# A change to a kernel

A Trainium2 kernel in raw Bass. Each change is traced through the code before it is run; then its result is given, and at the end why.

## The inputs

From the reference program:

~~~python
D_MODEL = 1024
BATCH = 1
SEQ = 256
DEPTH = 1
HEAD_DIM = 64
D_MIX = D_MODEL
MOBA_HEADS = 8
MOBA_BLOCK = 256
MOBA_TOPK = 3
DIFF_HEADS = 4
DIFF_V_DIM = 2 * HEAD_DIM
Q_BLOCK = 128
MOBA_W = MOBA_HEADS * HEAD_DIM
DIFF_QK_W = DIFF_HEADS * 2 * HEAD_DIM
DIFF_V_W = DIFF_HEADS * DIFF_V_DIM
PROJ_COLS = 3 * MOBA_W + 2 * DIFF_QK_W + DIFF_V_W
SPLITS = (MOBA_W, 2 * MOBA_W, 3 * MOBA_W, 3 * MOBA_W + DIFF_QK_W, 3 * MOBA_W + 2 * DIFF_QK_W)
PEER_HEADS = 8
PEER_N_KEYS = 128
PEER_N_EXPERTS = PEER_N_KEYS * PEER_N_KEYS
PEER_D_QUERY = 256
PEER_D_HALF = PEER_D_QUERY // 2
PEER_TOPK = 16
PEER_CHUNK = 128
RMS_EPS = 1e-6
kernel_name = 'hybrid_moba_diffattn_peer_layer'
_drawn_inputs = setup_inputs
def setup_inputs(seed: int = 0) -> dict:
    key = jax.random.key(seed)
    ks = jax.random.split(key, 13)
    f32 = jnp.float32
    def nrm(k, shape, scale):
        return jax.random.normal(k, shape, f32) * scale
    def gain(k, shape):
        return 1.0 + 0.02 * jax.random.normal(k, shape, f32)
    return {
        'x': nrm(ks[0], (BATCH, SEQ, D_MODEL), 1.0),
        'norm1_g': gain(ks[1], (DEPTH, D_MODEL)),
        'w_in': nrm(ks[2], (DEPTH, D_MODEL, PROJ_COLS), D_MODEL ** -0.5),
        'moba_qk_norm_g': gain(ks[3], (DEPTH, 2, HEAD_DIM)),
        'diff_qk_norm_g': gain(ks[4], (DEPTH, 2, HEAD_DIM)),
        'diff_lambda': nrm(ks[5], (DEPTH, 4, HEAD_DIM), 0.1),
        'diff_subln_g': gain(ks[6], (DEPTH, DIFF_V_DIM)),
        'w_out': nrm(ks[7], (DEPTH, D_MIX, D_MODEL), D_MIX ** -0.5),
        'norm2_g': gain(ks[8], (DEPTH, D_MODEL)),
        'peer_w_query': nrm(ks[9], (DEPTH, D_MODEL, PEER_HEADS * PEER_D_QUERY), D_MODEL ** -0.5),
        'peer_sub_keys': nrm(ks[10], (DEPTH, PEER_HEADS, 2, PEER_N_KEYS, PEER_D_HALF), PEER_D_HALF ** -0.5),
        'peer_u': nrm(ks[11], (DEPTH, PEER_N_EXPERTS, D_MODEL), D_MODEL ** -0.5),
        'peer_v': nrm(ks[12], (DEPTH, PEER_N_EXPERTS, D_MODEL), 0.3),
    }
def setup_inputs(seed=0):
    import zlib
    import numpy as np
    out = dict(_drawn_inputs(seed))
    spreads = {}
    factors = {'moba_qk_norm_g': 5.768, 'diff_qk_norm_g': 3.136, 'diff_subln_g': 3.366, 'norm2_g': 3.195}
    for name, (base, spread) in spreads.items():
        noise = np.random.default_rng([zlib.crc32(name.encode()), seed]).standard_normal(out[name].shape)
        drawn = base * np.exp(spread * noise) if base else spread * noise
        out[name] = __import__('jax').numpy.asarray(drawn.astype(out[name].dtype))
    for name, factor in factors.items():
        out[name] = (out[name] * factor).astype(out[name].dtype)
    return out
~~~

## The kernel

This version passes the check below. Parts that the changes do not touch are left out, as marked.

~~~python
import math
from contextlib import ExitStack
import concourse.bass as bass
from concourse import mybir
F32 = mybir.dt.float32
F32R = mybir.dt.float32r
U32 = mybir.dt.uint32
BF16 = mybir.dt.bfloat16
ALU = mybir.AluOpType
ACT = mybir.ActivationFunctionType
AX = mybir.AxisListType
P = 128
SEQ = 256
D = 1024
HALVES = SEQ // P
KD = D // P
HEAD = 64
MOBA_HEADS = 8
DIFF_HEADS = 4
COLS = 512
TOPK = 16
PEER_HEADS = 8
N_KEYS = 128
SLOTS = PEER_HEADS * TOPK
HP = PEER_HEADS * 2
TILES = N_KEYS
EPS = 1e-6
LAM_INIT = 0.8 - 0.6 * math.exp(-0.3 * 0)
MASKED = -1.0e30
REMOVED = -3.0e38
W_LOADS = 4
W_PARTS = 3
CHUNK = 4 * COLS
PROJ_CHUNKS = 12
W_CHUNKS = PROJ_CHUNKS + 4 + 8
TAIL_TILES = 4
GATE_TILES = 16
LAG = TAIL_TILES + GATE_TILES
assert LAG % 4 == 0 and TILES % 4 == 0
CAND_ROWS = 17
BLOCK_ORDER = [3, 4, 5, 0, 1, 2]
QK_TURN = {0: 0, 1: 1, 3: 2, 4: 3}
QK_TENSOR = [2, 3, 0, 1]
INSTANCES = MOBA_HEADS + 2 * DIFF_HEADS
MIXES = MOBA_HEADS + DIFF_HEADS
TOK_STEP = 8
GROUP = 2
G1, G2, GQK, GSUB = 0, 8, 16, 20
N_GAINS = 21
def layer(nc, x, norm1_g, w_in, moba_g, diff_g, diff_lambda, subln_g, w_out, norm2_g, w_query, sub_keys,
          peer_u, peer_v, out):
    keep = ExitStack()
    base = (nc.sbuf_base + 31) // 32 * 32
    class Region:
        def __init__(self, at):
            self.at = at
        def put(self, name, shape, dt=F32):
            t = nc.alloc_sbuf_tensor_at(name, shape, dt, offset=self.at)
            size = 2 if dt == BF16 else 4
            for n in shape[1:]:
                size *= n
            self.at += (size + 31) // 32 * 32
            return t
    whole = Region(base)
    ident = whole.put("ident", [P, P])
    gains = whole.put("gains", [P, N_GAINS])
    routes = whole.put("routes", [P, 5, SEQ], BF16)
    xn_hi = whole.put("xn_hi", [P, KD, SEQ], F32R)
    xn_lo = whole.put("xn_lo", [P, KD, SEQ], F32R)
    stream_at = whole.at
    u_raw = whole.put("u_raw", [P, 2, D])
    v_raw = whole.put("v_raw", [P, 2, D])
    ut_hi_at = whole.at
    ut_hi = whole.put("ut_hi", [P, 2, KD, P], F32R)
    ut_lo = whole.put("ut_lo", [P, 2, KD, P], F32R)
    h_out = whole.put("h_out", [P, 2, SEQ])
    h_in = whole.put("h_in", [P, 2, SEQ])
    split_at = whole.at
    act_hi = whole.put("act_hi", [P, 2, SEQ], F32R)
    act_lo = whole.put("act_lo", [P, 2, SEQ], F32R)
    v_hi = whole.put("v_hi", [P, 2, D], F32R)
    v_lo = whole.put("v_lo", [P, 2, D], F32R)
    whole.at += 2048
    arena_at = whole.at
    gate_m = whole.put("gate_m", [P, SEQ, N_KEYS])
    over = Region(split_at)
    hot = over.put("hot", [P, 2, 2, N_KEYS, TOK_STEP], BF16)
    gated1 = over.put("gated1", [P, 2, 3, N_KEYS, TOK_STEP], BF16)
    key_no = over.put("key_no", [P, N_KEYS, TOK_STEP], BF16)
    assert over.at <= arena_at
    over = Region(ut_hi_at)
    ut_plain = over.put("ut_plain", [P, 2, KD, P])
    over = Region(split_at)
    qT = over.put("qT", [P, 2, SEQ])
    over = Region(arena_at)
    w_raw = over.put("w_raw", [P, W_LOADS, CHUNK])
    w_hi = over.put("w_hi", [P, W_PARTS, 4, COLS], F32R)
    under_feat = Region(over.at)
    qk_raw = under_feat.put("qk_raw", [P, HALVES, COLS])
    squares = under_feat.put("squares", [P, 2, COLS])
    featT = over.put("featT", [P, KD, SEQ])
    skT = over.put("skT", [P, HP, N_KEYS])
    routing_at = over.at
    bias_t = over.put("bias_t", [P, MOBA_HEADS, 3 * P])
    v_sb = over.put("v_sb", [P, 2, HALVES, COLS])
    x_sb = over.put("x_sb", [P, HALVES, D])
# ... lines 107 to 114 left out
    for name, n in (("ssq", 2), ("ms", 2), ("sd", 2), ("rstd", 2), ("dots", 2), ("edots", 2), ("lam", 2),
                    ("qk_ss", 64), ("qk_ms", 64), ("qk_sd", 64), ("qk_rs", 64), ("nmax", 32), ("sums", 32),
                    ("rsum", 32), ("rlam", 8), ("d_ss", 8), ("d_ms", 8), ("d_sd", 8), ("d_rs", 8),
                    ("ssq2", 4), ("ms2", 2), ("sd2", 2), ("rstd2", 2), ("ssq2s", 2), ("unused", 2)):
        tiny[name] = over.put("t_" + name, [P, n])
    assert over.at <= arena_at + 4 * SEQ * N_KEYS
    over = Region(stream_at)
    qkT = over.put("qkT", [P, 4, 4, SEQ])
    normed = over.put("normed", [P, 2, COLS])
    expd = over.put("expd", [P, 4, 3 * P])
    mixed = over.put("mixed", [P, 2, 3 * P])
    w_lo = over.put("w_lo", [P, W_PARTS, 4, COLS], F32R)
    assert over.at <= arena_at
    over = Region(routing_at)
    scores = over.put("scores", [P, HALVES, HP, N_KEYS])
    key_val = over.put("key_val", [P, HALVES, HP, TOPK])
    key_idx = over.put("key_idx", [P, HALVES, HP, TOPK], U32)
    cand = over.put("cand", [P, 2, HALVES, CAND_ROWS * 8])
    best = over.put("best", [P, HALVES, PEER_HEADS, TOPK])
    pos = over.put("pos", [P, HALVES, PEER_HEADS, TOPK], U32)
    key_idb = over.put("key_idb", [P, 2, 2, TOPK, HALVES, GROUP], BF16)
    pos_u = over.put("pos_u", [P, 2, TOPK, HALVES, GROUP], U32)
    pos_b = over.put("pos_b", [P, 3, TOPK, HALVES, GROUP], BF16)
    match = over.put("match", [P, 2, 2, TOPK, HALVES * GROUP * TOPK], BF16)
    iota16 = over.put("iota16", [P, TOPK, HALVES * GROUP * TOPK], BF16)
# ... lines 140 to 144 left out
    with keep:
        h_spill = nc.dram_tensor("h_spill", (TILES, P, SEQ), F32, kind="Internal").ap()
        ps = [keep.enter_context(nc.psum_tensor(f"bank{i}", [P, COLS], F32)) for i in range(8)]
        def sem(name):
            return keep.enter_context(nc.semaphore(name))
# ... lines 150 to 152 left out
        sk_loaded = sem("sk_loaded")
        w_loaded = [sem(f"w_loaded{i}") for i in range(W_LOADS)]
        u_loaded = [sem(f"u_loaded{i}") for i in range(2)]
        v_loaded = [sem(f"v_loaded{i}") for i in range(2)]
# ... lines 157 to 172 left out
        feat_ready = [sem("feat_ready_even"), sem("feat_ready_odd")]
        w_hi_done = sem("w_hi_done")
        w_lo_done = sem("w_lo_done")
        proj_done = sem("proj_done")
        w_used = sem("w_used")
# ... lines 178 to 207 left out
        x2_done = sem("x2_done")
# ... lines 209 to 212 left out
        xn_lo_done = sem("xn_lo_done")
        query_done = sem("query_done")
        query_ready = sem("query_ready")
        scores_done = sem("scores_done")
# ... lines 217 to 242 left out
        def need(eng, s, value):
            if not isinstance(value, int) or value > 0:
                eng.wait_ge(s, value)
        def w_source(j):
            if j >= PROJ_CHUNKS + 4:
                c = j - PROJ_CHUNKS - 4
                return w_query[0, :, c * 256:(c + 1) * 256].rearrange("(k p) n -> p k n", p=P)
            w, kh = divmod(j, 2)
            m, c = (w_in, BLOCK_ORDER[w]) if w < 6 else (w_out, w - 6)
            if w >= 6:
                kh = 1 - kh
            return m[0, kh * COLS:(kh + 1) * COLS, c * COLS:(c + 1) * COLS].rearrange("(k p) n -> p k n", p=P)
        def instance(n):
            if n < MOBA_HEADS:
                return 0, 1, n // 2, HEAD * (n % 2), n
            i, j = divmod(n - MOBA_HEADS, 2)
            return 2, 3, i, HEAD * j, 2 * i + 1
        def normalise(eng, q):
            eng.tensor_tensor(normed[:, q % 2, :].rearrange("p (h d) -> p h d", d=HEAD),
                              qk_raw[:, q % 2, :].rearrange("p (h d) -> p h d", d=HEAD),
                              tiny["qk_rs"][:, 8 * q:8 * q + 8].unsqueeze(2).to_broadcast([P, 8, HEAD]), ALU.mult)\
               .then_inc(normed_ready, 1)
# ... lines 265 to 279 left out
        def group_bank(w, h):
            return h + 2 if w == 0 else h
        def tail_bank(s):
            return 2 if s == TAIL_TILES - 1 else 2 + s % 2
        first_v = TILES - LAG
        def v_slot(q):
            if q < 2:
                return v_raw[:, q, :], v_hi[:, q, :], v_lo[:, q, :]
            return (u_raw[:, q - 2, :], ut_hi[:, q - 2, :, :].rearrange("p k n -> p (k n)"),
                    ut_lo[:, q - 2, :, :].rearrange("p k n -> p (k n)"))
        def v_arrival(q, e4):
            if q < 2:
                return v_loaded[q], e4 * 16 + (first_v // 2 * 16 + 16)
            return vx_loaded[q - 2], e4 * 16 + 16
        block = keep.enter_context(nc.Block())
        @block.sync
        def _(sp):
            for h in range(HALVES):
                sp.dma_start(x_sb[:, h, :], x[0, h * P:(h + 1) * P, :]).then_inc(x_loaded[h], 16)
            for j in range(W_CHUNKS):
                if j >= W_LOADS:
                    sp.wait_ge(w_lo_done if j - W_LOADS < PROJ_CHUNKS + 4 else w_used, j - W_LOADS + 1)
                n = 4 if j < PROJ_CHUNKS + 4 else KD
                sp.dma_start(w_raw[:, j % W_LOADS, :].rearrange("p (k n) -> p k n", k=n), w_source(j))\
                  .then_inc(w_loaded[j % W_LOADS], 16)
                if j == 0:
                    rows = [(G1, KD, norm1_g[0].rearrange("(r c) -> r c", c=P)), (G2, KD, norm2_g[0].rearrange("(r c) -> r c", c=P)),
# ... lines 307 to 316 left out
            def load_u(t, p, held=True):
                if held:
                    sp.wait_ge(ut_done, 2 * t - 2)
                sp.dma_start(u_raw[:, p, :], peer_u[0, bass.ds(t * P, P), :]).then_inc(u_loaded[p], 16)
            def load_v(t, p, held=True):
                if held:
                    sp.wait_ge(v_lo_done, t - 1)
                sp.dma_start(v_raw[:, p, :], peer_v[0, bass.ds(t * P, P), :]).then_inc(v_loaded[p], 16)
            def store_h(t, p):
                sp.wait_ge(gelu_done, t + 1)
                sp.dma_start(h_spill[bass.ds(t, 1), :, :].rearrange("a p c -> (a p) c"), h_out[:, p, :])\
                  .then_inc(h_stored[p], 16)
            def load_h(t, p, held=True):
                if held:
                    sp.wait_ge(act_lo_done, t - 1)
                sp.wait_ge(h_stored[p], (t - p) * 8 + 16)
                sp.dma_start(h_in[:, p, :], h_spill[bass.ds(t, 1), :, :].rearrange("a p c -> (a p) c"))\
                  .then_inc(h_loaded[p], 16)
            sp.wait_ge(w_used, PROJ_CHUNKS + 4)
            load_u(0, 0, False)
            load_u(1, 1, False)
# ... lines 338 to 410 left out
            def link(ins):
                links[0] += 1
                ins.then_inc(pool_link, 1)
                pool.wait_ge(pool_link, links[0])
# ... lines 415 to 417 left out
                resolve(pool, link, q)
                pool.sem_inc(resolved, 1)
        @block.scalar
        def _(act):
            act.wait_ge(ident_ready, 1)
            act.activation(tiny["unused"][:, :], ident[:, 0:2], ACT.Sqrt)
            for h in range(HALVES):
                act.wait_ge(x_loaded[h], 16)
                act.activation(scaled[:, h, :], x_sb[:, h, :], ACT.Square, accum_out=tiny["ssq"][:, h:h + 1])\
                   .then_inc(ssq_done, 1)
            def w_upper(j):
                act.wait_ge(w_loaded[j % W_LOADS], 16 * (j // W_LOADS + 1))
                need(act, w_used, j - W_PARTS + 1)
                act.activation(w_hi[:, j % W_PARTS, :, :].rearrange("p k n -> p (k n)"), w_raw[:, j % W_LOADS, :], ACT.Copy)\
                   .then_inc(w_hi_done, 1)
            act.wait_ge(ms_ready, 1)
            act.activation(tiny["sd"][:, :], tiny["ms"][:, :], ACT.Sqrt).then_inc(sd_ready, 1)
            def feat_upper(at, pair, bank, gain):
                act.wait_ge(feat_done, at)
                for i in range(2):
                    k = 2 * pair + i
                    ins = act.activation(xn_hi[:, k, :], ps[bank][:, i * SEQ:(i + 1) * SEQ], ACT.Copy,
                                         scale=gain(k))
                ins.then_inc(xn_hi_done, 1)
            w_upper(0)
            act.wait_ge(gainsT_done, 1)
            act.activation(gains[:, :], ps[0][:, 0:N_GAINS], ACT.Copy).then_inc(gains_ready, 1)
# ... lines 445 to 450 left out
            for pair in range(4):
                feat_upper(pair + 1, pair, 4 + pair, lambda k: gains[:, G1 + k:G1 + k + 1])
            w_upper(1)
            def group_copies(w):
                for h in range(HALVES):
                    if h == 0:
                        act.wait_ge(proj_done, w + 1)
                    else:
                        act.wait_ge(w_used, 2 * w + 2)
                    if w in QK_TURN:
                        need(act, normed_ready, 2 * QK_TURN[w] + h - 1)
                        to = qk_raw[:, h, :]
                    else:
                        to = v_sb[:, 1 - w // 3, h, :]
                    act.activation(to, ps[group_bank(w, h)][:, :], ACT.Copy).then_inc(copied, 1)
            def qkT_evac(q, bank):
                b, h = QK_TENSOR[q // 2], q % 2
                act.wait_ge(qkT_done, q + 1)
                act.activation(qkT[:, b, :, h * P:(h + 1) * P], ps[bank][:, :].rearrange("p (b t) -> p b t", b=4),
                               ACT.Copy, scale=gains[:, GQK + b:GQK + b + 1]).then_inc(qkT_ready, 1)
            def skT_evac(j, bank):
                act.wait_ge(skT_done, j + 1)
                act.activation(skT[:, 4 * j:4 * j + 4, :], ps[bank][:, :].rearrange("p (a n) -> p a n", a=4), ACT.Copy)\
                   .then_inc(skT_ready, 1)
            def exponentials(n, slot, row):
                for h, lo, hi in ((0, 0, P), (1, P, 3 * P)):
                    c = h * INSTANCES + n
                    ins = act.activation(expd[:, slot, lo:hi], logits[:, row, lo:hi], ACT.Exp,
                                         bias=tiny["nmax"][:, c:c + 1], accum_out=tiny["sums"][:, c:c + 1])
                return ins
            def d_exps(i):
                for j in range(2):
                    act.wait_ge(d_nmax_ready, 2 * i + j + 1)
                    need(act, mixed_ready, i - 1)
                    exponentials(MOBA_HEADS + 2 * i + j, 2 * (i % 2) + j, j).then_inc(d_exp_done, 1)
            def d_probs_evac(i):
                act.wait_ge(d_probsT_done, i + 1)
                need(act, d_heads_done, i - 1)
                act.activation(probsT[:, i % 2, :], ps[5][:, 0:3 * P], ACT.Copy).then_inc(d_probsT_ready, 1)
            for j in range(PROJ_CHUNKS):
# ... lines 491 to 517 left out
                if turn is not None:
                    cols = slice(16 * turn, 16 * turn + 16)
                    act.wait_ge(qk_ms_ready, turn + 1)
                    act.activation(tiny["qk_sd"][:, cols], tiny["qk_ms"][:, cols], ACT.Sqrt).then_inc(qk_sd_ready, 1)
                if j == PROJ_CHUNKS - 1:
                    act.wait_ge(d_ms_ready, 1)
# ... lines 524 to 537 left out
            def mix_upper(at, pair):
                act.wait_ge(feat_done, at)
                act.activation(xn_hi[:, 2 * pair:2 * pair + 2, :].rearrange("p k t -> p (k t)"), ps[pair][:, :], ACT.Copy,
                               scale=1.0 if pair < 2 else gains[:, GSUB:GSUB + 1]).then_inc(xn_hi_done, 1)
            mix_upper(5, 2)
            mix_upper(6, 3)
            def exps(n):
                act.wait_ge(nmax_ready, n + 1)
                need(act, probsT_done, n - 3)
                exponentials(n, n % 4, n % 2).then_inc(exp_done, 1)
            def probs_evac(m):
                act.wait_ge(probsT_done, m + 1)
                need(act, heads_done, m - 1)
                act.activation(probsT[:, m % 2, :], ps[2 + m % 2][:, 0:3 * P], ACT.Copy).then_inc(probsT_ready, 1)
            exps(0)
            for m in range(MOBA_HEADS):
# ... lines 554 to 556 left out
                if m == 1:
                    w_upper(14)
            for pair in (0, 1):
                mix_upper(6 + pair + 1, pair)
            w_upper(15)
            act.activation(tiny["unused"][:, :], tiny["sd"][:, :], ACT.Sqrt)
            for h in range(HALVES):
                for c in range(2):
                    act.wait_ge(x2_done, 2 * h + c + 1)
                    act.activation(scaled[:, h, c * COLS:(c + 1) * COLS], ps[4 + 2 * h + c][:, :], ACT.Square,
                                   accum_out=tiny["ssq2"][:, 2 * h + c:2 * h + c + 1]).then_inc(ssq_done, 1)
                act.wait_ge(ms_ready, h + 2)
                act.activation(tiny["sd2"][:, h:h + 1], tiny["ms2"][:, h:h + 1], ACT.Sqrt).then_inc(sd_ready, 1)
            act.wait_ge(rstd2_ready, 2)
            act.activation(scaled[:, 1, COLS:D], ps[7][:, :], ACT.Copy, scale=tiny["rstd2"][:, 1:2]).then_inc(x2_scaled, 1)
            for pair in (0, 2):
                act.wait_ge(feat_done, 8 + pair + 1)
                for k in (2 * pair, 2 * pair + 1):
                    ins = act.activation(featT[:, k, :], ps[(pair + 2) % 4][:, (k % 2) * SEQ:(k % 2 + 1) * SEQ], ACT.Copy,
                                         scale=gains[:, G2 + k:G2 + k + 1])
                ins.then_inc(feat_ready[0], 1)
            for pair in range(4):
                act.wait_ge(feat_ready[pair % 2], pair // 2 + 1)
                act.activation(xn_hi[:, 2 * pair:2 * pair + 2, :], featT[:, 2 * pair:2 * pair + 2, :], ACT.Copy)\
                   .then_inc(xn_hi_done, 1)
            def scores_evac(hp):
                act.wait_ge(scores_done, hp + 1)
                act.activation(scores[:, :, hp, :], ps[hp % 2][:, 0:SEQ].rearrange("p (h n) -> p h n", h=2), ACT.Copy)\
                   .then_inc(scores_ready, 1)
            for hp in range(HP):
                act.wait_ge(query_done, hp + 1)
                if hp >= 2:
                    act.wait_ge(scores_done, hp - 1)
                act.activation(qT[:, hp % 2, :], ps[2 + hp % 2][:, 0:SEQ], ACT.Copy).then_inc(query_ready, 1)
                if hp == 0:
                    scores_evac(0)
                elif hp > 1:
                    scores_evac(hp - 1)
            scores_evac(HP - 1)
            def ut_split_half(t, p, b):
                need(act, ut_done, 2 * t + (b + 1))
                if b == 0:
                    need(act, h_done, t - 1)
                act.activation(ut_hi[:, p, 4 * b:4 * b + 4, :].rearrange("p a b -> p (a b)"), ps[b][:, :], ACT.Copy)\
                   .then_inc(ut_hi_done, 1)
            def ut_split(t, p):
                ut_split_half(t, p, 0)
                ut_split_half(t, p, 1)
            def gelu(t, p, bank):
                need(act, h_done, t + 1)
                need(act, h_stored[p], (t - p) * 8)
                act.activation(h_out[:, p, :], ps[bank][:, 0:SEQ], ACT.Gelu).then_inc(gelu_done, 1)
            def v_split(t, p):
                need(act, act_done, t + 1)
                need(act, v_used, t - 1)
                act.activation(act_hi[:, p, :], h_in[:, p, :], ACT.Copy).then_inc(act_hi_done, 1)
                need(act, v_loaded[p], (t - p) * 8 + 16)
                act.activation(v_hi[:, p, :], v_raw[:, p, :], ACT.Copy).then_inc(v_hi_done, 1)
            def ut_copy(t, p):
                for b in range(2):
                    need(act, ut_done, 2 * t + (b + 1))
                    if b == 0:
                        need(act, h_done, t - 1)
                    act.activation(ut_plain[:, p, 4 * b:4 * b + 4, :].rearrange("p a b -> p (a b)"), ps[b][:, :], ACT.Copy)\
                       .then_inc(ut_hi_done, 1)
            ut_copy(0, 0)
            for s in range(TAIL_TILES):
                t = s + 1
                if t < TAIL_TILES:
                    ut_copy(t, t % 2)
                else:
                    ut_split(t, t % 2)
                gelu(s, s % 2, tail_bank(s))
# ... lines 630 to 632 left out
            def gate_evac(i, n):
                act.wait_ge(gate_done, 4 * i + (n + 1))
                act.activation(gate_m[:, bass.ds(i * 16 + 4 * n, 4), :].rearrange("p a b -> p (a b)"), ps[3][:, :],
                               ACT.Copy).then_inc(gate_ready, 1)
            def gate_step(i, p, first):
                s = i + TAIL_TILES
                ut_split_half(s + 1, 1 - p, 0)
                if not first:
                    gate_evac(i - 1, 2)
                ut_split_half(s + 1, 1 - p, 1)
                if not first:
                    gate_evac(i - 1, 3)
                gate_evac(i, 0)
                gelu(s, p, 2)
                gate_evac(i, 1)
# ... lines 648 to 672 left out
            def last_v_split(q, e4):
                t = e4 * 4 + (first_v + q)
                raw, hi, _ = v_slot(q)
                act.wait_ge(*v_arrival(q, e4))
                if isinstance(e4, int):
                    act.wait_ge(v_used, t - 1)
                else:
                    act.wait_ge(v_used, t - 3)
                act.activation(hi, raw, ACT.Copy).then_inc(v_hi_done, 1)
                act.wait_ge(act_done, t + 1)
                act.wait_ge(v_used, t - 1)
                act.activation(act_hi[:, q % 2, :], h_in[:, q % 2, :], ACT.Copy).then_inc(act_hi_done, 1)
# ... lines 685 to 698 left out
        def _(dve):
            steps = [0]
            def mark(ins):
                steps[0] += 1
                ins.then_inc(dve_step, 1)
                return steps[0]
            def link(ins):
                dve.wait_ge(dve_step, mark(ins))
            dve.wait_ge(ssq_done, 2)
            dve.tensor_scalar(tiny["ms"][:, :], tiny["ssq"][:, :], 1.0 / D, EPS, ALU.mult, ALU.add).then_inc(ms_ready, 1)
            dve.wait_ge(sd_ready, 1)
            link(dve.reciprocal(tiny["rstd"][:, :], tiny["sd"][:, :]))
            for h in range(HALVES):
                dve.tensor_scalar(scaled[:, h, :], x_sb[:, h, :], tiny["rstd"][:, h:h + 1], None, ALU.mult)\
                   .then_inc(scaled_ready, 1)
            def w_rest(j):
                dve.wait_ge(w_hi_done, j + 1)
                dve.tensor_tensor(w_lo[:, j % W_PARTS, :, :].rearrange("p k n -> p (k n)"), w_raw[:, j % W_LOADS, :],
                                  w_hi[:, j % W_PARTS, :, :].rearrange("p k n -> p (k n)").bitcast(F32), ALU.subtract)\
                   .then_inc(w_lo_done, 1)
            def feat_rest(at, pair, bank, gain):
                dve.wait_ge(xn_hi_done, at)
                for i in range(2):
                    k = 2 * pair + i
                    src, hi = ps[bank][:, i * SEQ:(i + 1) * SEQ], xn_hi[:, k, :].bitcast(F32)
                    ins = dve.scalar_tensor_tensor(xn_lo[:, k, :], src, gain(k), hi, ALU.mult, ALU.subtract)
                ins.then_inc(xn_lo_done, 1)
            w_rest(0)
            for pair in range(4):
                feat_rest(pair + 1, pair, 4 + pair, lambda k: gains[:, G1 + k:G1 + k + 1])
            w_rest(1)
            dve.wait_ge(lam_loaded, 16)
            for i in range(2):
# ... lines 732 to 735 left out
            def bias_and_max(n, bank, row):
                table = instance(n)[4]
                link(dve.tensor_tensor(logits[:, row, :], ps[bank][:, 0:3 * P], bias_t[:, table, :], ALU.add))
                for h, lo, hi in ((0, 0, P), (1, P, 3 * P)):
                    c = h * INSTANCES + n
                    ins = dve.tensor_reduce(tiny["nmax"][:, c:c + 1], logits[:, row, lo:hi], AX.X, ALU.max, negate=True)
                return ins
            def d_bias_and_max(i):
                for j in range(2):
                    dve.wait_ge(d_logits_done, 2 * i + j + 1)
                    need(dve, d_exp_done, 2 * (i - 1) + j + 1)
                    bias_and_max(MOBA_HEADS + 2 * i + j, 2 + j, j).then_inc(d_nmax_ready, 1)
# ... lines 748 to 816 left out
            def mix_rest(at, pair):
                dve.wait_ge(xn_hi_done, at)
                lo = xn_lo[:, 2 * pair:2 * pair + 2, :].rearrange("p k t -> p (k t)")
                hi = xn_hi[:, 2 * pair:2 * pair + 2, :].rearrange("p k t -> p (k t)").bitcast(F32)
                if pair < 2:
                    ins = dve.tensor_tensor(lo, ps[pair][:, :], hi, ALU.subtract)
                else:
                    ins = dve.scalar_tensor_tensor(lo, ps[pair][:, :], gains[:, GSUB:GSUB + 1], hi, ALU.mult, ALU.subtract)
                ins.then_inc(xn_lo_done, 1)
            for n in range(MOBA_HEADS):
                dve.wait_ge(logits_done, n + 1)
# ... lines 828 to 832 left out
                if n == 3:
                    w_rest(14)
            dve.wait_ge(exp_done, MOBA_HEADS)
            for h in range(HALVES):
# ... lines 837 to 846 left out
            for pair in (0, 1):
                mix_rest(6 + pair + 1, pair)
            w_rest(15)
            for h in range(HALVES):
                dve.wait_ge(ssq_done, 2 + 2 * h + 2)
                link(dve.tensor_tensor(tiny["ssq2s"][:, h:h + 1], tiny["ssq2"][:, 2 * h:2 * h + 1],
                                       tiny["ssq2"][:, 2 * h + 1:2 * h + 2], ALU.add))
                dve.tensor_scalar(tiny["ms2"][:, h:h + 1], tiny["ssq2s"][:, h:h + 1], 1.0 / D, EPS, ALU.mult, ALU.add)\
                   .then_inc(ms_ready, 1)
                dve.wait_ge(sd_ready, h + 2)
                dve.reciprocal(tiny["rstd2"][:, h:h + 1], tiny["sd2"][:, h:h + 1]).then_inc(rstd2_ready, 1)
                dve.wait_ge(rstd2_ready, h + 1)
                for c in range(2 - h):
                    dve.tensor_scalar(scaled[:, h, c * COLS:(c + 1) * COLS], ps[4 + 2 * h + c][:, :],
                                      tiny["rstd2"][:, h:h + 1], None, ALU.mult).then_inc(x2_scaled, 1)
            for pair in (1, 3):
                dve.wait_ge(feat_done, 8 + pair + 1)
                for k in (2 * pair, 2 * pair + 1):
                    ins = dve.tensor_scalar(featT[:, k, :], ps[(pair + 2) % 4][:, (k % 2) * SEQ:(k % 2 + 1) * SEQ],
                                            gains[:, G2 + k:G2 + k + 1], None, ALU.mult)
                ins.then_inc(feat_ready[1], 1)
            for pair in range(4):
                dve.wait_ge(xn_hi_done, 8 + pair + 1)
                dve.tensor_tensor(xn_lo[:, 2 * pair:2 * pair + 2, :], featT[:, 2 * pair:2 * pair + 2, :],
                                  xn_hi[:, 2 * pair:2 * pair + 2, :].bitcast(F32), ALU.subtract).then_inc(xn_lo_done, 1)
            def top_keys(hp):
                dve.wait_ge(scores_ready, hp + 1)
                at = [0, 0]
                for r in range(2):
                    val = [key_val[:, h, hp, 8 * r:8 * r + 8] for h in range(HALVES)]
                    for h in range(HALVES):
                        if r:
                            dve.wait_ge(dve_step, at[h])
                        at[h] = mark(dve.max(val[h], scores[:, h, hp, :]))
                    for h in range(HALVES):
                        dve.wait_ge(dve_step, at[h])
                        last = mark(dve.max_index(key_idx[:, h, hp, 8 * r:8 * r + 8], val[h], scores[:, h, hp, :]))
                        if r == 0:
                            at[h] = mark(dve.match_replace(scores[:, h, hp, :], val[h], scores[:, h, hp, :], REMOVED))
                return at[1], last
            def top_candidates(i, values_at):
                dve.wait_ge(dve_step, values_at)
                v1, v2 = key_val[:, :, 2 * i, :], key_val[:, :, 2 * i + 1, :]
                mark(dve.tensor_tensor(cand[:, i % 2, :, 0:TOPK], v1[:, :, 0:1].to_broadcast([P, HALVES, TOPK]), v2, ALU.add))
                grid = [P, HALVES, TOPK - 1, 8]
                link(dve.tensor_tensor(cand[:, i % 2, :, TOPK:].rearrange("p h (a b) -> p h a b", b=8),
                                       v1[:, :, 1:].unsqueeze(3).to_broadcast(grid),
                                       v2[:, :, 0:8].unsqueeze(2).to_broadcast(grid), ALU.add))
                at = [0, 0]
                for r in range(2):
                    top = slice(8 * r, 8 * r + 8)
                    for h in range(HALVES):
                        if r:
                            dve.wait_ge(dve_step, at[h])
                        at[h] = mark(dve.max(best[:, h, i, top], cand[:, i % 2, h, :]))
                    for h in range(HALVES):
                        dve.wait_ge(dve_step, at[h])
                        last = mark(dve.max_index(pos[:, h, i, top], best[:, h, i, top], cand[:, i % 2, h, :]))
                        if r == 0:
                            at[h] = mark(dve.match_replace(cand[:, i % 2, h, :], best[:, h, i, top], cand[:, i % 2, h, :],
                                                           REMOVED))
                return last
            def places(q):
                heads = slice(GROUP * q, GROUP * q + GROUP)
                need(dve, resolved, q - 1)
                for a in range(2):
# ... lines 913 to 922 left out
                link(dve.tensor_scalar(add, row, 1.0, 8.0, ALU.is_equal, ALU.mult))
                link(dve.tensor_tensor(b_of, place, add, ALU.add))
                slots = HALVES * GROUP * TOPK
                dve.tensor_tensor(match[:, q % 2, :, :, :],
                                  pos_b[:, 0:2, :, :, :].rearrange("p a s h g -> p a (s h g)").unsqueeze(2)
                                  .to_broadcast([P, 2, TOPK, slots]),
                                  iota16[:, :, :].unsqueeze(1).to_broadcast([P, 2, TOPK, slots]), ALU.is_equal)\
                   .then_inc(places_ready, 1)
                dve.wait_ge(places_ready, q + 1)
            dve.wait_ge(iota_ready, 2)
            for hp in range(HP):
                values_at, last = top_keys(hp)
                if hp % 2:
                    last = top_candidates(hp // 2, values_at)
                if hp % (2 * GROUP) == 2 * GROUP - 1:
                    dve.wait_ge(dve_step, last)
                    places(hp // (2 * GROUP))
            wide = [P, HALVES, PEER_HEADS, TOPK]
            dve.tensor_tensor(gexp[:, :, :, :], best[:, :, :, :], best[:, :, :, 0:1].to_broadcast(wide), ALU.subtract)\
               .then_inc(gexp_in, 1)
            resolve(dve, link, PEER_HEADS // GROUP - 1)
            dve.wait_ge(gexp_done, 1)
            link(dve.tensor_reduce(gsum[:, 0, :, :], gexp[:, :, :, :], AX.X, ALU.add))
            link(dve.reciprocal(gsum[:, 1, :, :], gsum[:, 0, :, :]))
            for h in range(HALVES):
# ... lines 948 to 950 left out
            def ut_rest_half(t, p, b):
                need(dve, ut_hi_done, 2 * t + (b + 1))
                if b == 0:
                    need(dve, h_done, t - 1)
                dve.tensor_tensor(ut_lo[:, p, 4 * b:4 * b + 4, :].rearrange("p a b -> p (a b)"), ps[b][:, :],
                                  ut_hi[:, p, 4 * b:4 * b + 4, :].rearrange("p a b -> p (a b)").bitcast(F32),
                                  ALU.subtract).then_inc(ut_lo_done, 1)
            def ut_rest(t, p):
                ut_rest_half(t, p, 0)
                ut_rest_half(t, p, 1)
# ... lines 961 to 971 left out
            def hot_rows(i, p, b, first):
                if not first:
                    dve.wait_ge(gate_done, 4 * i + (2 * b - 2))
                cols = bass.ds(i * 16 + b * TOK_STEP, TOK_STEP)
                def rows(a, n):
                    return routes[:, a:a + n, cols].unsqueeze(2).to_broadcast([P, n, N_KEYS, TOK_STEP])
                dve.tensor_tensor(hot[:, b, :, :, :], key_no[:, :, :].unsqueeze(1).to_broadcast([P, 2, N_KEYS, TOK_STEP]),
                                  rows(0, 2), ALU.is_equal).then_inc(hot_ready, 1)
                t = i + (TAIL_TILES + 1)
                if not first:
# ... lines 982 to 985 left out
                dve.tensor_tensor(gated1[:, b, :, :, :],
                                  hot[:, b, 0, :, :].unsqueeze(1).to_broadcast([P, 3, N_KEYS, TOK_STEP]),
                                  rows(2, 3), ALU.mult).then_inc(hot_ready, 1)
                if first and b:
                    ut_rest_half(t, p, 1)
            def gate_step(i, p, first):
                for b in range(2):
                    hot_rows(i, 1 - p, b, first)
# ... lines 994 to 998 left out
            def gated(t, p):
                need(dve, h_loaded[p], (t - p) * 8 + 16)
                dve.tensor_tensor(h_in[:, p, :], h_in[:, p, :],
                                  gate_m[:, :, bass.ds(t, 1)].rearrange("p c a -> p (c a)"), ALU.mult).then_inc(act_done, 1)
            def v_rest(t, p):
                need(dve, act_hi_done, t + 1)
                need(dve, v_used, t - 1)
                dve.tensor_tensor(act_lo[:, p, :], h_in[:, p, :], act_hi[:, p, :].bitcast(F32), ALU.subtract)\
                   .then_inc(act_lo_done, 1)
                need(dve, v_hi_done, t + 1)
                dve.tensor_tensor(v_lo[:, p, :], v_raw[:, p, :], v_hi[:, p, :].bitcast(F32), ALU.subtract)\
                   .then_inc(v_lo_done, 1)
# ... lines 1011 to 1030 left out
            def last_v_rest(q, e4):
                t = e4 * 4 + (first_v + q)
                raw, hi, lo = v_slot(q)
                gated(t, q % 2)
                dve.wait_ge(v_hi_done, t + 1)
                dve.tensor_tensor(lo, raw, hi.bitcast(F32), ALU.subtract).then_inc(v_lo_done, 1)
                dve.wait_ge(act_hi_done, t + 1)
                dve.tensor_tensor(act_lo[:, q % 2, :], h_in[:, q % 2, :], act_hi[:, q % 2, :].bitcast(F32), ALU.subtract)\
                   .then_inc(act_lo_done, 1)
# ... lines 1040 to 1047 left out
        def _(pe):
            mm = pe.matmul
            pe.wait_ge(ident_ready, 1)
            def feat_transposes(pair, bank):
                for i in range(2):
                    k = 2 * pair + i
                    for h in range(HALVES):
                        ins = pe.transpose(ps[bank][:, i * SEQ + h * P:i * SEQ + (h + 1) * P],
                                           scaled[:, h, k * P:(k + 1) * P], ident[:, :])
                ins.then_inc(feat_done, 1)
# ... lines 1058 to 1063 left out
            def chunk_products(j, kh, h, bank, start, stop, ks=range(4)):
                for k in ks:
                    for n, (a, b) in enumerate(((xn_hi, w_hi), (xn_hi, w_lo), (xn_lo, w_hi))):
                        ins = mm(ps[bank][:, :], a[:, 4 * kh + k, h * P:(h + 1) * P], b[:, j % W_PARTS, k, :],
                                 start=start and k == 0 and n == 0, stop=stop and k == 3 and n == 2)
                return ins
            def qk_transposes(q, bank):
                pe.wait_ge(normed_ready, q + 1)
                for b in range(4):
                    ins = pe.transpose(ps[bank][:, b * P:(b + 1) * P], normed[:, q % 2, b * P:(b + 1) * P], ident[:, :])
                ins.then_inc(qkT_done, 1)
            def key_transposes(j, bank):
                for i in range(4):
                    ins = pe.transpose(ps[bank][:, i * P:(i + 1) * P], sk_nat[:, 4 * j + i, :], ident[:, :])
                ins.then_inc(skT_done, 1)
            def logits_of(n, bank):
                q, k, b, r, _ = instance(n)
                rows = slice(r, r + HEAD)
                mm(ps[bank][:, 0:P], qkT[rows, q, b, 0:P], qkT[rows, k, b, 0:P], start=True, stop=True)
                return mm(ps[bank][:, P:3 * P], qkT[rows, q, b, P:SEQ], qkT[rows, k, b, :], start=True, stop=True)
            def probs_transposes(src, bank):
                for i in range(3):
                    ins = pe.transpose(ps[bank][:, i * P:(i + 1) * P], src[:, i * P:(i + 1) * P], ident[:, :])
                return ins
            def times_values(pT, kind, bank, cols):
                mm(ps[bank][:, cols], pT[:, 0:P], v_sb[:, kind, 0, cols], start=True, stop=True)
                mm(ps[bank + 1][:, cols], pT[:, P:2 * P], v_sb[:, kind, 0, cols], start=True, stop=False)
                return mm(ps[bank + 1][:, cols], pT[:, 2 * P:3 * P], v_sb[:, kind, 1, cols], start=False, stop=True)
            def diff_stage(s):
                if s >= 2:
                    pe.wait_ge(mixed_ready, s - 1)
                    need(pe, d_probsT_ready, s - 2)
                    probs_transposes(mixed[:, s % 2, :], 5).then_inc(d_probsT_done, 1)
                if s < DIFF_HEADS:
                    for j in range(2):
                        need(pe, d_nmax_ready, 2 * (s - 1) + j + 1)
                        logits_of(MOBA_HEADS + 2 * s + j, 2 + j).then_inc(d_logits_done, 1)
                if s >= 2:
                    pe.wait_ge(d_probsT_ready, s - 1)
                    times_values(probsT[:, s % 2, :], 1, 6, slice((s - 2) * P, (s - 1) * P)).then_inc(d_heads_done, 1)
            for j in range(PROJ_CHUNKS):
                w, kh = divmod(j, 2)
                pe.wait_ge(w_hi_done if j < 2 else w_lo_done, j + 1)
                if j < 2:
                    for n in range(3):
                        if n == 1:
                            pe.wait_ge(w_lo_done, j + 1)
                        for k in range(4):
                            if k % 2 == 0 and n != 1:
                                pe.wait_ge((xn_hi_done, None, xn_lo_done)[n], 2 * kh + k // 2 + 1)
                            for h in range(HALVES):
                                a, b = (xn_hi, xn_hi, xn_lo)[n], (w_hi, w_lo, w_hi)[n]
                                ins = mm(ps[group_bank(0, h)][:, :], a[:, 4 * kh + k, h * P:(h + 1) * P], b[:, j, k, :],
                                         start=j == 0 and n == 0 and k == 0, stop=j == 1 and n == 2 and k == 3)
                                if h == 0 and j == 1 and n == 2 and k == 3:
                                    ins.then_inc(proj_done, 1)
                    ins.then_inc(w_used, 1)
                for h in range(HALVES if j >= 2 else 0):
                    if kh == 0 and w > 1:
                        pe.wait_ge(copied, 2 * w + h - 1)
                    ins = chunk_products(j, kh, h, group_bank(w, h), kh == 0, kh == 1)
                    if h:
                        ins.then_inc(w_used, 1)
                    elif kh:
                        ins.then_inc(proj_done, 1)
# ... lines 1129 to 1158 left out
            def moba_values(m):
                pe.wait_ge(probsT_ready, m + 1)
                if m == 0:
                    pe.wait_ge(skT_ready, 4)
                times_values(probsT[:, m % 2, :], 0, 4, slice(m * HEAD, (m + 1) * HEAD)).then_inc(heads_done, 1)
            def x_into(h):
                for c in range(2):
                    mm(ps[4 + 2 * h + c][:, :], ident[:, :], x_sb[:, h, c * COLS:(c + 1) * COLS], start=True, stop=False)
            def diff_out(n):
                c, k = divmod(n, 4)
                if k == 0:
                    pe.wait_ge(w_lo_done, PROJ_CHUNKS + 2 * c + 1)
                if n == 0:
                    pe.wait_ge(xn_lo_done, 6)
                chunk_products(PROJ_CHUNKS + 2 * c, 1, 1, 6 + c, False, False, [k])
            for n in range(2):
# ... lines 1175 to 1204 left out
            for h in range(HALVES):
                for c in range(2):
                    j = PROJ_CHUNKS + 2 * c
                    if h == 0:
                        pe.wait_ge(w_lo_done, j + 1)
                        chunk_products(j, 1, 0, 4 + c, False, False).then_inc(w_used, 1)
                        pe.wait_ge(w_lo_done, j + 2)
                        if c == 0:
                            pe.wait_ge(xn_lo_done, 8)
                    chunk_products(j + 1, 0, h, 4 + 2 * h + c, False, True).then_inc(x2_done, 1)
            pe.wait_ge(x2_done, 4)
            pe.sem_inc(w_used, 1)
            pe.sem_inc(w_used, 1)
            for h in range(HALVES):
                pe.wait_ge(x2_scaled, 2 * h + 2)
# ... lines 1220 to 1226 left out
            def key_scores(hp):
                pe.wait_ge(query_ready, hp + 1)
                if hp >= 2:
                    pe.wait_ge(scores_ready, hp - 1)
                for h in range(HALVES):
                    ins = mm(ps[hp % 2][:, h * P:(h + 1) * P], qT[:, hp % 2, h * P:(h + 1) * P], skT[:, hp, :],
                             start=True, stop=True)
                ins.then_inc(scores_done, 1)
            for hp in range(HP):
                c = hp % 2
                j = PROJ_CHUNKS + 4 + hp // 2
                if c == 0:
                    pe.wait_ge(w_loaded[j % W_LOADS], 16 * (j // W_LOADS + 1))
                if hp >= 2:
                    pe.wait_ge(query_ready, hp - 1)
                for k in range(KD):
                    if hp == 0 and k % 2 == 0:
                        pe.wait_ge(feat_ready[k // 2 % 2], k // 4 + 1)
                    ins = mm(ps[2 + hp % 2][:, 0:SEQ], w_raw[:, j % W_LOADS, 2 * k * P + c * P:2 * k * P + (c + 1) * P],
                             featT[:, k, :], start=k == 0, stop=k == KD - 1)
                ins.then_inc(query_done, 1)
                if c == 1:
                    pe.wait_ge(query_done, hp + 1)
                    pe.sem_inc(w_used, 1)
                if hp == 0:
                    key_scores(0)
                elif hp > 1:
                    key_scores(hp - 1)
            key_scores(HP - 1)
            def transposes(t, p, halves=(0, 1), plain=False):
                if 0 in halves:
                    need(pe, u_loaded[p], (t - p) * 8 + 16)
                for b in halves:
                    if plain:
                        need(pe, ut_hi_done, 2 * t + (b - 1))
                    else:
                        need(pe, ut_lo_done, 2 * t + (b - 1 - 2 * TAIL_TILES))
                    for i in range(4):
                        k = 4 * b + i
                        ins = pe.transpose(ps[b][:, i * P:(i + 1) * P], u_raw[:, p, k * P:(k + 1) * P], ident[:, :])
                    ins.then_inc(ut_done, 1)
            def x_dot_u(t, p, bank, ks):
                for k in ks:
                    for n, (a, b) in enumerate(((ut_hi, xn_hi), (ut_hi, xn_lo), (ut_lo, xn_hi))):
                        ins = mm(ps[bank][:, 0:SEQ], a[:, p, k, :], b[:, k, :], start=k == 0 and n == 0,
                                 stop=k == KD - 1 and n == 2)
                if KD - 1 in ks:
                    ins.then_inc(h_done, 1)
            def times_v(t, p, q=None, last=False):
                need(pe, act_lo_done, t + 1)
                need(pe, v_lo_done, t + 1)
                _, hi, lo = v_slot(p if q is None else q)
                for h in range(HALVES):
                    for a, b in ((act_hi, hi), (act_hi, lo), (act_lo, hi)):
                        for c in range(2):
                            ins = mm(ps[4 + 2 * h + c][:, :], a[:, p, h * P:(h + 1) * P], b[:, c * COLS:(c + 1) * COLS],
                                     start=False, stop=True, skip_group_check=True)
                    if last and h == 0:
                        ins.then_inc(y_half_done, 1)
                ins.then_inc(v_used, 1)
            pe.wait_ge(xn_lo_done, 12)
            pe.wait_ge(scores_ready, HP)
            transposes(0, 0, plain=True)
# ... lines 1290 to 1308 left out
            def gate_tokens(i, n, first=False):
                b = n // 2
                if n % 2 == 0:
                    pe.wait_ge(hot_ready, 4 * i + (2 * b + 2))
                if not first:
                    pe.wait_ge(gate_ready, 4 * i + n)
                for j in range(4):
                    tok = 4 * (n % 2) + j
                    for a in range(3):
                        ins = mm(ps[3][:, j * P:(j + 1) * P], hot[:, b, 1, :, tok], gated1[:, b, a, :, tok],
                                 start=a == 0, stop=a == 2)
                ins.then_inc(gate_done, 1)
# ... lines 1321 to 1355 left out
            def full_step(s, p, last=False):
                if not last:
                    transposes(s + 1, 1 - p)
                need(pe, ut_lo_done, 2 * s + (2 - 2 * TAIL_TILES))
                need(pe, gelu_done, s - 1)
                x_dot_u(s, p, 2 + p, range(KD))
                times_v(s - LAG, p)
# ... lines 1363 to 1372 left out
_INS = ['x', 'norm1_g', 'w_in', 'moba_qk_norm_g', 'diff_qk_norm_g', 'diff_lambda', 'diff_subln_g', 'w_out', 'norm2_g',
        'peer_w_query', 'peer_sub_keys', 'peer_u', 'peer_v']
def kernel(**inputs):
# ... lines 1376 to 1381 left out
    for name in _INS:
        a = _np.ascontiguousarray(inputs[name])
        arrays[f"in_{name}_dram"] = a
        args.append(nc.dram_tensor(f"in_{name}_dram", a.shape, _mybir.dt.from_np(a.dtype), kind="ExternalInput").ap())
    args.append(nc.dram_tensor("out_0_dram", (1, SEQ, D), _mybir.dt.float32, kind="ExternalOutput").ap())
# ... lines 1387 to 1390 left out
~~~

## The check

Each version is built for the chip and then run in the instruction-level simulator with its race detector on. The run must end, and the outputs must be finite and agree with the reference within bounds. A version can fail by a data race, a semaphore race, a deadlock, NaN or inf, wrong values, a read of memory that it has not written, or a refusal by the build. The simulator fills memory that was never written with NaN and refuses most reads of bytes that still belong to an earlier tile.

## Change 1, to the kernel above

~~~diff
--- before.py
+++ after.py
@@ -32,6 +32,7 @@
 W_PARTS = 3
 CHUNK = 4 * COLS
 PROJ_CHUNKS = 12
+SPLIT_QUERIES = (17, 18, 19)
 W_CHUNKS = PROJ_CHUNKS + 4 + 8
 TAIL_TILES = 4
 GATE_TILES = 16
@@ -90,8 +91,6 @@
     assert over.at <= arena_at
     over = Region(ut_hi_at)
     ut_plain = over.put("ut_plain", [P, 2, KD, P])
-    over = Region(split_at)
-    qT = over.put("qT", [P, 2, SEQ])
     over = Region(arena_at)
     w_raw = over.put("w_raw", [P, W_LOADS, CHUNK])
     w_hi = over.put("w_hi", [P, W_PARTS, 4, COLS], F32R)
@@ -124,6 +123,7 @@
     expd = over.put("expd", [P, 4, 3 * P])
     mixed = over.put("mixed", [P, 2, 3 * P])
     w_lo = over.put("w_lo", [P, W_PARTS, 4, COLS], F32R)
+    qT = over.put("qT", [P, 2, SEQ])
     assert over.at <= arena_at
     over = Region(routing_at)
     scores = over.put("scores", [P, HALVES, HP, N_KEYS])
@@ -427,7 +427,10 @@
                    .then_inc(ssq_done, 1)
             def w_upper(j):
                 act.wait_ge(w_loaded[j % W_LOADS], 16 * (j // W_LOADS + 1))
-                need(act, w_used, j - W_PARTS + 1)
+                if j < PROJ_CHUNKS + 4:
+                    need(act, w_used, j - W_PARTS + 1)
+                else:
+                    act.wait_ge(x2_done, {17: 2, 18: 4, 19: 3}[j])
                 act.activation(w_hi[:, j % W_PARTS, :, :].rearrange("p k n -> p (k n)"), w_raw[:, j % W_LOADS, :], ACT.Copy)\
                    .then_inc(w_hi_done, 1)
             act.wait_ge(ms_ready, 1)
@@ -567,6 +570,8 @@
                                    accum_out=tiny["ssq2"][:, 2 * h + c:2 * h + c + 1]).then_inc(ssq_done, 1)
                 act.wait_ge(ms_ready, h + 2)
                 act.activation(tiny["sd2"][:, h:h + 1], tiny["ms2"][:, h:h + 1], ACT.Sqrt).then_inc(sd_ready, 1)
+                if h == 0:
+                    w_upper(SPLIT_QUERIES[0])
             act.wait_ge(rstd2_ready, 2)
             act.activation(scaled[:, 1, COLS:D], ps[7][:, :], ACT.Copy, scale=tiny["rstd2"][:, 1:2]).then_inc(x2_scaled, 1)
             for pair in (0, 2):
@@ -592,6 +597,8 @@
                     scores_evac(0)
                 elif hp > 1:
                     scores_evac(hp - 1)
+                if hp < 2:
+                    w_upper(SPLIT_QUERIES[hp + 1])
             scores_evac(HP - 1)
             def ut_split_half(t, p, b):
                 need(act, ut_done, 2 * t + (b + 1))
@@ -712,7 +719,7 @@
                 dve.tensor_scalar(scaled[:, h, :], x_sb[:, h, :], tiny["rstd"][:, h:h + 1], None, ALU.mult)\
                    .then_inc(scaled_ready, 1)
             def w_rest(j):
-                dve.wait_ge(w_hi_done, j + 1)
+                dve.wait_ge(w_hi_done, j + 1 if j < PROJ_CHUNKS + 4 else j)
                 dve.tensor_tensor(w_lo[:, j % W_PARTS, :, :].rearrange("p k n -> p (k n)"), w_raw[:, j % W_LOADS, :],
                                   w_hi[:, j % W_PARTS, :, :].rearrange("p k n -> p (k n)").bitcast(F32), ALU.subtract)\
                    .then_inc(w_lo_done, 1)
@@ -859,6 +866,8 @@
                 for c in range(2 - h):
                     dve.tensor_scalar(scaled[:, h, c * COLS:(c + 1) * COLS], ps[4 + 2 * h + c][:, :],
                                       tiny["rstd2"][:, h:h + 1], None, ALU.mult).then_inc(x2_scaled, 1)
+                if h == 0:
+                    w_rest(SPLIT_QUERIES[0])
             for pair in (1, 3):
                 dve.wait_ge(feat_done, 8 + pair + 1)
                 for k in (2 * pair, 2 * pair + 1):
@@ -932,6 +941,8 @@
             dve.wait_ge(iota_ready, 2)
             for hp in range(HP):
                 values_at, last = top_keys(hp)
+                if hp < 2:
+                    w_rest(SPLIT_QUERIES[hp + 1])
                 if hp % 2:
                     last = top_candidates(hp // 2, values_at)
                 if hp % (2 * GROUP) == 2 * GROUP - 1:
@@ -1239,11 +1250,21 @@
                     pe.wait_ge(w_loaded[j % W_LOADS], 16 * (j // W_LOADS + 1))
                 if hp >= 2:
                     pe.wait_ge(query_ready, hp - 1)
-                for k in range(KD):
-                    if hp == 0 and k % 2 == 0:
-                        pe.wait_ge(feat_ready[k // 2 % 2], k // 4 + 1)
-                    ins = mm(ps[2 + hp % 2][:, 0:SEQ], w_raw[:, j % W_LOADS, 2 * k * P + c * P:2 * k * P + (c + 1) * P],
-                             featT[:, k, :], start=k == 0, stop=k == KD - 1)
+                y = ps[2 + hp % 2][:, 0:SEQ]
+                if j in SPLIT_QUERIES:
+                    pe.wait_ge(w_lo_done, j)
+                    pe.wait_ge(xn_lo_done, 12)
+                    for k in range(KD):
+                        rows, cols = k // 2, slice((k % 2) * 2 * P + c * P, (k % 2) * 2 * P + (c + 1) * P)
+                        for n, (a, b) in enumerate(((w_hi, xn_hi), (w_hi, xn_lo), (w_lo, xn_hi))):
+                            ins = mm(y, a[:, j % W_PARTS, rows, cols], b[:, k, :], start=k == 0 and n == 0,
+                                     stop=k == KD - 1 and n == 2)
+                else:
+                    for k in range(KD):
+                        if hp == 0 and k % 2 == 0:
+                            pe.wait_ge(feat_ready[k // 2 % 2], k // 4 + 1)
+                        ins = mm(y, w_raw[:, j % W_LOADS, 2 * k * P + c * P:2 * k * P + (c + 1) * P], featT[:, k, :],
+                                 start=k == 0, stop=k == KD - 1)
                 ins.then_inc(query_done, 1)
                 if c == 1:
                     pe.wait_ge(query_done, hp + 1)
~~~

### Trace

1. The diff, hunk by hunk.
- New constant `SPLIT_QUERIES = (17, 18, 19)`.
- `qT` leaves `split_at` and is placed after `w_lo` in the `stream_at` region.
- `w_upper(j)`: chunks from 16 up wait on `x2_done` (2, 4, 3) instead of `w_used`.
- ACT: `w_upper(17)` in the `h == 0` turn; `w_upper(18)` and `w_upper(19)` in query turns 0 and 1.
- DVE: `w_rest` waits `w_hi_done >= j` for query chunks; 17 is placed after the `h == 0` scaling, 18 and 19 after `top_keys(0)` and `top_keys(1)`.
- PE: hp 2 to 7 use three products from `w_hi`, `w_lo`, `xn_hi`, `xn_lo` into banks 2 and 3.

2. Bytes from `stream_at`. `qkT` takes 16384, `normed` 4096, `expd` 6144 and `mixed` 3072, so `w_lo` begins at 29696. Its slots are 29696–37888, 37888–46080 and 46080–54272, and `qT` is 54272–56320. The arena begins at 16384 (raw) + 16384 (ut) + 4096 (h) + 4096 (act) + 16384 (v) + 2048 = 59392. The assert holds with 3072 to spare. The old `qT` at 36864 would have met `w_lo` slot 0; the new one does not.

3. Who else holds the bytes of `qT` and `w_lo` in the query phase? `u_raw` and `v_raw` end at 16384, so early loads touch only old `qkT` bytes. `ut_plain` is 16384–24576. `key_no` is 57344–59392, beyond `qT`. `hot` is 36864–45056 and `gated1` 45056–57344; both overlap, but the printed `hot_rows` writes are DVE work after the hp loop. That loop has passed `scores_ready >= 16`, which ACT gives after `scores_done >= 16`. On PE matmuls complete in program order, as the Trainium skill's TensorE page states, so the last `w_lo` and `qT` reads are finished. `h_out` and `ut_lo` belong to the expert phase, behind PE transposes that wait `scores_ready, HP`. No early overlap appears.

4. Slots of `w_hi`: 17 % 3 = 2, 18 % 3 = 0, 19 % 3 = 1. Their last owners are chunks 14, 15 and 13. In the x2 loop, `x2_done` 1 to 4 are (h0,c0), (h0,c1), (h1,c0), (h1,c1).
- Chunk 14 is read by `diff_out` for half 1, whose uses lie before the loop, and by h0,c1. For h1 the printed loop reads only `j + 1`. So 2 frees slot 2.
- Chunk 15 is read last in h1,c1, so 4 frees slot 0.
- Chunk 13 is read last in h1,c0, so 3 frees slot 1.
The calls of `diff_out` are in left-out lines 1175–1204. These precede the loop, and the half-1 banks need their products before `stop=True`.

5. Does `w_lo` have the same protection? DVE writes slot 2 after `w_hi_done >= 17`, incremented by ACT after `x2_done >= 2`. Slots 0 and 1 follow alike through 18 and 19. The counts fit: chunks 0 to 15 give 16, chunk 16 is not split, and so 17 gives 17. PE's `pe.wait_ge(w_lo_done, j)` has the same offset: 17, 18, 19.

6. Raw chunks. `w_upper(17)` waits `w_loaded[1] >= 80`; chunks 1, 5, 9, 13 and 17 make exactly five loads. 18 and 19 use `w_loaded[2]` and `[3]` at 80. SP issues chunk 17 after `w_lo_done >= 14`, 18 after 15 and 19 after 16. Can SP overwrite a raw slot still being split? Chunk 21 needs `w_used >= 18`. The x2 part ends at 16, chunk 16 gives 17, and chunk 17 gives 18 only after PE passed `w_lo_done >= 17` and `query_done`. ACT and DVE reads of that raw slot lie before this. Chunks 22 and 23 need 19 and 20, behind `w_lo_done` 18 and 19. The next increments of `w_loaded` are likewise ordered after ACT's waits.

7. Does SP's test change meaning now that `w_lo_done` grows past 16? Its largest wait is 16, at j = 19, before `w_rest(17)`. From j = 20 it uses `w_used`. Every increment of `w_lo_done` comes from DVE in order, so no value can be met by a different producer.

8. Deadlock check at h = 0. ACT does Sqrt, then `w_upper(17)`, whose conditions rest on PE and SP only. DVE issues reciprocal and two scalings, then waits `w_hi_done >= 17`. ACT needs DVE only for `ms_ready >= 2`, already given. PE's transposes wait `x2_scaled`, issued before `w_rest`. ACT's h = 1 turn needs `ms_ready >= 3` after DVE finishes `w_rest(17)`; no circle.

9. Query turns. hp 0 and 1 use plain `w_raw` with chunk 16. ACT evacuates query 0 and score 0, then splits 18; DVE finishes `top_keys(0)` and waits `w_hi_done >= 18`. ACT evacuates query 1 and splits 19. PE at hp 2 needs `w_lo_done >= 17`, given long before, and `xn_lo_done >= 12`, given before DVE's hp loop. It then runs `key_scores(1)`, giving `scores_ready >= 2`. DVE has done `w_rest(18)` by then, runs `top_keys(1)` and `w_rest(19)`. PE at hp 4 needs 18, at hp 6 needs 19; DVE reaches 19 from score 1 alone. A middle turn, hp 5, uses `query_ready >= 4` for bank 3. From hp 8 on the old branch runs, up to hp 15 with chunk 23.

10. Is `w_rest(18)` between `top_keys(0)` and later uses harmful to linked values? `top_keys` returns `dve_step` values; `w_rest` does not call `mark`. For hp 1, `top_candidates(0, values_at)` still waits the right step. Nothing shifts.

11. Layout. The raw chunk is k-major with 256 columns: flat 256k + n. Viewed as [4, 512], k = 5 lands at row 2, columns 256 + n; the code uses `k // 2` and `(k % 2) * 2 * P + c * P`. k = 0 gives row 0, k = 7 row 3 with columns 256 to 511. Stationary is [128,128], moving [128,256], output 256 columns of one bank. Both operands are F32R in SBUF, as in `x_dot_u`. `start` is set at k = 0, n = 0 only.

12. Are `xn_hi` and `xn_lo` the right features? ACT rewrites `xn_hi` from `featT` (`xn_hi_done` 9 to 12), DVE `xn_lo` to 12 after waiting those. PE's wait on 12 covers both. No later write to them is printed.

13. Could the values drift? The dropped product is lo times lo, the same scheme as the input projections and the output product upstream. Top-k selection over near ties is sensitive, and three of eight heads move from plain fp32. The error is of the kind already present in the features, so a flip is possible but unlikely.

14. `w_hi` neighbours. It sits in the arena below `featT` and `routing_at`, so `scores` does not reach it; `gate_m` comes later. The places of `scaled` and `sk_nat` (lines 107–114) are left out, so an alias there cannot be judged.

15. Weighing. No printed line gives a race, cycle or illegal operand. The riskiest access is ACT's write of `w_hi` slot 0 for chunk 18, over chunk 15; `act.wait_ge(x2_done, {17: 2, 18: 4, 19: 3}[j])` closes it with 4. The remaining risks are rounding in the routing and an unseen alias. The forecast is that the version will pass.

Verdict before the run: it passes the check (chance of passing: 86 in 100).

### Result

The version passed the check.

## Why change 1 passed

A near version failed with a data race:

~~~text
RaceCondition: Single-core race (core 0)
WRITE(qT_69) without proper synchronization with prior op WRITE(w_lo_115) which is DVE instruction #173, but this WRITE is only synchronized with DVE instructions through #162.
Prior Instruction I-1673 : DVE TensorTensor wait:S[w_hi_done]>=18 out=[dt.float32r@w_lo_115_set:[[6144, 128], [1, 2048]]] in=[dt.float32@w_raw_70_set+4096:[[8192, 128], [1, 2048]], dt.float32@w_hi_71_set:[[6144, 128], [1, 2048]]] op=AluOpType.subtract  update:S[w_lo_done]++1
[cut]
~~~

From that version to this one:

~~~diff
--- before.py
+++ after.py
@@ -92,6 +92,4 @@
     over = Region(ut_hi_at)
     ut_plain = over.put("ut_plain", [P, 2, KD, P])
-    over = Region(split_at)
-    qT = over.put("qT", [P, 2, SEQ])
     over = Region(arena_at)
     w_raw = over.put("w_raw", [P, W_LOADS, CHUNK])
@@ -126,4 +124,5 @@
     mixed = over.put("mixed", [P, 2, 3 * P])
     w_lo = over.put("w_lo", [P, W_PARTS, 4, COLS], F32R)
+    qT = over.put("qT", [P, 2, SEQ])
     assert over.at <= arena_at
     over = Region(routing_at)
~~~

The new split keeps `w_lo` live into the query phase, up to hp 7, while ACT is writing `qT`. Counted from `stream_at`, `w_lo` covers bytes 29696 to 54272 in slots of 8192. Change 1 puts `qT` directly after it, at 54272 to 56320, still below `arena_at` at 59392. No byte is shared, so nothing has to order the two.

The near version kept `qT` at `split_at`, bytes 36864 to 38912. Its row 0 is the last 1024 bytes of `w_lo` slot 0 and its row 1 the first 1024 of slot 1. The message names I-1673, which waits `w_hi_done` at 18, reads `w_raw` at +4096 and writes `w_lo` from the slot 0 start: `w_rest(18)`. The racing write of `qT` is likely the copy at hp 2. Its waits, `query_done` and `scores_done`, imply chunk 17's remainder but not chunk 18's.

The deciding rule is that overlapping writes from two engines need a semaphore order; the message applies it, and the skill page on architecture calls unsynced access a real hazard. Before change 1 the same placement was safe: the last `w_lo` reads, of chunk 15, came before `x2_done` reached 4, ahead of every `qT` write.

Slot reuse holds through `act.wait_ge(x2_done, {17: 2, 18: 4, 19: 3}[j])`. Behaviour on the chip was not run.

The trace in hindsight. The forecast was right. Step 2 decided it: it set `qT` beyond `w_lo` and saw that the old place met slot 0. It stopped short, since the old row 1 also met slot 1. Step 9 is false in "DVE has done `w_rest(18)` by then": `scores_ready` at 2 depends on ACT and PE, and nothing there waits for DVE's chunk 18. The near version's message shows that order missing at a `qT` write. The no-deadlock finding survives, because `w_rest(18)` waits only for `w_hi_done` at 18, which ACT gives in turn 0 without needing DVE's later work; PE's wait for `w_lo_done` at 18 at hp 4 orders the reads of that slot. Steps 4 and 14 leaned on left-out lines, the `diff_out` calls and the places of `scaled` and `sk_nat`; the pass settles both for the simulator, and as to step 13's doubt it shows that no routing flip took the outputs out of bounds on the tested inputs.

To carry over. When a change gives an overlaid buffer a second use in a later phase, add up in bytes every buffer that shares its range and is live in that phase, and look for a wait between each overlapping pair.
